# A change to a kernel

A Trainium2 kernel in raw Bass. Each change is traced through the code before it is run; then its result is given, and at the end why.

## The inputs

From the reference program:

~~~python
D_MODEL = 1024
BATCH = 1
SEQ = 1024
DEPTH = 1
MLA_HEADS = 8
Q_LORA_RANK = 256
KV_LORA_RANK = 128
QK_NOPE_DIM = 64
QK_ROPE_DIM = 32
V_HEAD_DIM = 64
ROPE_THETA = 10000.0
Q_BLOCK = 128
SSM_GROUP = 16
SSM_GROUPS = 32
SSM_WIDTH = SSM_GROUP * SSM_GROUPS
SSM_STATE = 64
DT_MIN = 0.001
DT_MAX = 0.1
D_FF = 2816
FFN_RES = 0.5
EPS = 1e-6
N_BRANCH = 2
MAX_POS_OFFSET = 4096
OFF_CQ = 0
OFF_CKV = OFF_CQ + Q_LORA_RANK
OFF_KR = OFF_CKV + KV_LORA_RANK
OFF_U = OFF_KR + QK_ROPE_DIM
OFF_GA = OFF_U + SSM_WIDTH
OFF_GS = OFF_GA + D_MODEL
IN_PROJ = OFF_GS + D_MODEL
kernel_name = "hybrid_mla_s5_macaron_encoder"
~~~

The reference program's inputs, by name, type and shape:

~~~text
x: float32 [1, 1024, 1024]
positions: int32 [1, 1024]
ffn1_norm: float32 [1, 1024]
ffn1_w_gate: float32 [1, 1024, 2816]
ffn1_w_up: float32 [1, 1024, 2816]
ffn1_w_down: float32 [1, 2816, 1024]
mix_norm: float32 [1, 1024]
w_in: float32 [1, 1024, 2976]
q_norm: float32 [1, 256]
w_uq: float32 [1, 256, 768]
kv_norm: float32 [1, 128]
w_ukv: float32 [1, 128, 1024]
w_o_attn: float32 [1, 512, 1024]
ssm_lambda_re: float32 [1, 2, 32, 64]
ssm_lambda_im: float32 [1, 2, 32, 64]
ssm_log_dt: float32 [1, 2, 32]
ssm_b_re: float32 [1, 2, 32, 64, 16]
ssm_b_im: float32 [1, 2, 32, 64, 16]
ssm_c_re: float32 [1, 2, 32, 16, 64]
ssm_c_im: float32 [1, 2, 32, 16, 64]
ssm_d: float32 [1, 512]
w_glu: float32 [1, 512, 1024]
b_glu: float32 [1, 1024]
w_o_ssm: float32 [1, 512, 1024]
w_out: float32 [1, 1024, 1024]
ffn2_norm: float32 [1, 1024]
ffn2_w_gate: float32 [1, 1024, 2816]
ffn2_w_up: float32 [1, 1024, 2816]
ffn2_w_down: float32 [1, 2816, 1024]
final_norm: float32 [1024]
~~~

## The kernel

This version passes the check below. Parts that the changes do not touch are left out, as marked.

~~~python
import math
from contextlib import ExitStack
import numpy as np
import concourse.bass as bass
from concourse import mybir
F32 = mybir.dt.float32
F32R = mybir.dt.float32r
I32 = mybir.dt.int32
ALU = mybir.AluOpType
ACT = mybir.ActivationFunctionType
AX = mybir.AxisListType
def two_pi_parts():
    rest, parts = 2 * math.pi, []
    for _ in range(3):
# ... lines 15 to 18 left out
P = 128
SEQ = 1024
D = 1024
F = 2816
ST = SEQ // P
KT = D // P
# ... lines 25 to 29 left out
def three_passes(pe, out, lhs_hi, lhs_lo, rhs_hi, rhs_lo, first, last):
    pe.matmul(out, lhs_hi, rhs_hi, start=first, stop=False)
    pe.matmul(out, lhs_hi, rhs_lo, start=False, stop=False)
    return pe.matmul(out, lhs_lo, rhs_hi, start=False, stop=last)
class Phase(ExitStack):
    def __init__(self, nc):
        super().__init__()
        self.taken = []
        def clear():
            if self.taken:
                nc.clear_and_free_semaphores(self.taken)
                nc.all_engine_barrier()
        self.callback(clear)
def semaphores(nc, ctx, tag):
    def sem(name):
        ctx.taken.append(nc.alloc_semaphore(f"{tag}_{name}"))
        return ctx.taken[-1]
    return sem
class Chain:
    def __init__(self, eng, s, n=0):
        self.eng, self.s, self.n = eng, s, n
# ... lines 51 to 61 left out
def reduce_angle(link, ang, turns, tmp, quarter):
    dve = link.eng
    link(dve.tensor_scalar(turns, ang, 1.0 / (2 * math.pi), quarter, ALU.mult, ALU.add))
    link(dve.tensor_scalar(turns, turns, ROUND, None, ALU.add))
    link(dve.tensor_scalar(turns, turns, ROUND, None, ALU.subtract))
    for part in TWO_PI_PARTS:
        link(dve.scalar_tensor_tensor(out=ang, in0=turns, scalar=-part, in1=ang, op0=ALU.mult, op1=ALU.add))
    if quarter:
# ... lines 70 to 110 stand in the diff
            pe.wait_ge(self.read[n % 2], n // 2)
# ... lines 112 to 118 stand in the diff
    def __init__(self, nc, ctx, tag, jobs, lhs, psum):
        sb = lambda n, s, d=F32: ctx.enter_context(nc.sbuf_tensor(f"{tag}_{n}", s, d))
        sem = semaphores(nc, ctx, tag)
        self.jobs, self.lhs, self.psum = jobs, lhs, psum
        self.raw = [sb(f"raw{i}", [P, HALF]) for i in range(2)]
        self.hi = sb("hi", [P, 2, HALF], F32R)
        self.lo = sb("lo", [P, 2, HALF], F32R)
        self.raw_in = [sem(f"raw_in{i}") for i in range(2)]
        self.hi_done, self.lo_done, self.k_done, self.mm_done, self.read = (sem(n) for n in ("hi_done", "lo_done", "k_done", "mm_done", "read"))
    def units(self):
        return [(j, k) for j in range(len(self.jobs)) for k in range(self.jobs[j][0].shape[0] // P)]
    def load(self, sp, n):
        units = self.units()
        w, parts, width = self.jobs[units[n][0]]
        k = units[n][1]
        if n >= 2:
            sp.wait_ge(self.lo_done, n - 1)
        for at, cols in parts:
            sp.dma_start(self.raw[n % 2][:, at:at + cols.stop - cols.start], w[k * P:(k + 1) * P, cols]).then_inc(self.raw_in[n % 2], 16)
# ... lines 138 to 140 left out
    def high(self, act, n):
        units = self.units()
        if n >= len(units):
            return
        width = self.jobs[units[n][0]][2]
        act.wait_ge(self.raw_in[n % 2], self.arrived(n))
        if n >= 2:
            act.wait_ge(self.k_done, n - 1)
        act.copy(self.hi[:, n % 2, 0:width], self.raw[n % 2][:, 0:width]).then_inc(self.hi_done, 1)
    def low(self, eng, n):
        units = self.units()
        if n >= len(units):
            return
        width = self.jobs[units[n][0]][2]
        eng.wait_ge(self.hi_done, n + 1)
        if n >= 2:
            eng.wait_ge(self.k_done, n - 1)
        eng.tensor_tensor(self.lo[:, n % 2, 0:width], self.raw[n % 2][:, 0:width], self.hi[:, n % 2, 0:width].bitcast(F32), ALU.subtract).then_inc(self.lo_done, 1)
    def products(self, pe, only=None):
        units = self.units()
        for n, (j, k) in enumerate(units):
# ... lines 162 to 164 left out
            last = k == w.shape[0] // P - 1
            pe.wait_ge(self.lo_done, n + 1)
            for m in range(ST):
                if k == 0 and j:
                    pe.wait_ge(self.read, (j - 1) * ST + m + 1)
                hi, lo = self.lhs(j, k, m)
                mm = three_passes(pe, self.psum[:, m, 0:width], hi, lo, self.hi[:, n % 2, 0:width], self.lo[:, n % 2, 0:width], k == 0, last)
                if m == ST - 1:
                    mm.then_inc(self.k_done, 1)
                elif last:
                    mm.then_inc(self.mm_done, 1)
    def wait_bank(self, eng, j, m):
        if m < ST - 1:
            eng.wait_ge(self.mm_done, j * (ST - 1) + m + 1)
        else:
            eng.wait_ge(self.k_done, sum(1 for u in self.units() if u[0] <= j))
class Norm:
    def __init__(self, nc, ctx, tag, gain, rows, ident, nT_hi, nT_lo, psum):
        sb = lambda n, s, d=F32: ctx.enter_context(nc.sbuf_tensor(f"{tag}_{n}", s, d))
        sem = semaphores(nc, ctx, tag)
        self.gain, self.rows, self.ident = gain, rows, ident
        self.hi, self.lo, self.psum = nT_hi, nT_lo, psum
        self.gb = sb("gb", [P, D])
        self.xn = sb("xn", [P, 2, D])
        self.stat = sb("stat", [P, 5, ST])
        self.s_gain, self.s_sq, self.s_var, self.s_sqrt, self.s_rstd = map(sem, ("gain", "sq", "var", "sqrt", "rstd"))
        self.s_xn, self.s_tr, self.s_hi, self.s_lo = map(sem, ("xn", "tr", "nhi", "nlo"))
    def load(self, sp):
        sp.dma_start(self.gb[:], self.gain.rearrange("(a d) -> a d", a=1).broadcast_to([P, D])).then_inc(self.s_gain, 16)
# ... lines 194 to 215 left out
    def dve_low(self, dve, m):
        sl = slice(m * P, (m + 1) * P)
        dve.wait_ge(self.s_hi, m + 1)
        ps = self.psum[:, 2 * (m % 4):2 * (m % 4) + 2, :].rearrange("p a (k s) -> p (a k) s", s=P)
        dve.tensor_tensor(self.lo[:, :, sl], ps, self.hi[:, :, sl].bitcast(F32), ALU.subtract).then_inc(self.s_lo, 1)
# ... lines 221 to 227 left out
    def act_high(self, act):
        for m in range(ST):
            act.wait_ge(self.s_tr, m + 1)
            ps = self.psum[:, 2 * (m % 4):2 * (m % 4) + 2, :].rearrange("p a (k s) -> p (a k) s", s=P)
            act.copy(self.hi[:, :, m * P:(m + 1) * P], ps).then_inc(self.s_hi, 1)
# ... lines 233 to 242 left out
def ffn_phase(nc, tag, gain, w_gate, w_up, w_down, rows, ident, psum, x=None, finish=None):
    NP = F // (2 * P)
    with Phase(nc) as ctx:
        sb = lambda n, s, d=F32: ctx.enter_context(nc.sbuf_tensor(f"{tag}_{n}", s, d))
        sem = semaphores(nc, ctx, tag)
# ... lines 248 to 250 left out
        raw = [sb(f"raw{i}", [P, D]) for i in range(3)]
# ... lines 252 to 259 left out
        raw_in = [sem(f"raw_in{i}") for i in range(3)]
# ... lines 261 to 266 left out
        ps = lambda slot, half: psum[:, 2 * slot + half, :]
# ... lines 268 to 275 left out
        def _(sp):
# ... lines 277 to 280 left out
            def unit(n, slot, src, third):
                if not isinstance(n, int) or n >= 3:
                    sp.wait_ge(w_lo_done, n - 2)
                sp.dma_start(raw[slot][:] if len(src.shape) == 2 else raw[slot][:].rearrange("p (k f) -> p k f", k=KT), src).then_inc(raw_in[slot], 16)
# ... lines 285 to 292 left out
            slot0 = 0
            for t in range(2):
                gu(0, t, 0)
            slot0, slotd = 4 % 3, (4 + 4) % 3
# ... lines 297 to 302 left out
        def split_high(act, slot, n3, dst):
            act.wait_ge(raw_in[slot], n3 * 16)
            act.copy(dst, raw[slot][:]).then_inc(w_hi_done, 1)
        def split_low(dve, slot, n, dst, hi):
            dve.wait_ge(w_hi_done, n + 1)
            dve.tensor_tensor(dst, raw[slot][:], hi.bitcast(F32), ALU.subtract).then_inc(w_lo_done, 1)
        @block.scalar
        def _(act):
# ... lines 311 to 316 left out
            def pair(p, par, first=False, last=False):
                for t in range(2):
# ... lines 319 to 335 left out
                    act.copy(hT_hi[:, par, t, :], h[:, t, :]).then_inc(h_hi_done, 1)
# ... lines 337 to 348 left out
        def _(dve):
# ... lines 350 to 358 left out
            def pair(p, par, first=False, last=False):
                base = p * 6 + 4
                for t in range(2):
                    def low(j):
                        if not last:
                            dve.wait_ge(gu_done, p * 4 + 2 * t + 1 + j)
                            u = 2 * t + j
                            split_low(dve, (u + 4) % 3, base + u, w_lo[:, t, j, :], w_hi[:, t, j, :])
                    low(0)
# ... lines 368 to 370 left out
                    low(1)
                    dve.wait_ge(h_hi_done, p * 2 + t + 1)
                    dve.tensor_tensor(hT_lo[:, par, t, :], h[:, t, :], hT_hi[:, par, t, :].bitcast(F32), ALU.subtract).then_inc(h_lo_done, 1)
# ... lines 374 to 388 left out
        def _(pe):
            norm.pe(pe)
            pe.wait_ge(norm.s_lo, ST)
            def gate_up(p):
                for t in range(2):
                    for j in range(2):
# ... lines 395 to 401 left out
                        for half in range(2):
                            for k in range(KT):
                                mm = three_passes(pe, ps(2 * t + j, half), w_hi[:, t, j, k * P:(k + 1) * P], w_lo[:, t, j, k * P:(k + 1) * P],
                                                  nT_hi[:, k, half * HALF:(half + 1) * HALF], nT_lo[:, k, half * HALF:(half + 1) * HALF],
                                                  k == 0, k == KT - 1)
                        mm.then_inc(gu_done, 1)
            def down(q, par, last=False):
                pe.wait_ge(h_lo_done, q * 2 + 2)
                pe.wait_ge(w_lo_done, q * 6 + 10 if not last else 4 + 6 * (NP - 1) + 2)
                for m in range(ST):
# ... lines 412 to 417 left out
                    for half in range(2):
                        for t in range(2):
                            mm = three_passes(pe, ps(m % 4, half), hT_hi[:, par, t, m * P:(m + 1) * P], hT_lo[:, par, t, m * P:(m + 1) * P],
                                              d_hi[:, t, half * HALF:(half + 1) * HALF], d_lo[:, t, half * HALF:(half + 1) * HALF],
                                              t == 0, t == 1)
                    mm.then_inc(down_tile, 1)
# ... lines 424 to 442 left out
GROUPS, STATE, SG = 32, 64, 16
T = P // SG
CH = SEQ // T
WIDTH = GROUPS * SG
SLOTS = 2 * T - 1
QR, KVR, NOPE, ROPE, VH, HEADS = 256, 128, 64, 32, 64, 8
OFF_CKV = QR
OFF_KR = OFF_CKV + KVR
OFF_U = OFF_KR + ROPE
# ... lines 452 to 458 stand in the diff
    sb = lambda n, s, d=F32: ctx.enter_context(nc.sbuf_tensor(f"{tag}_{n}", s, d))
    return sb, semaphores(nc, ctx, tag)
def project_phase(nc, w, rows, ident, psum, nT_hi, nT_lo, u, kept, latent_rows):
    with Phase(nc) as ctx:
        sb, sem = tools(nc, ctx, "pj")
        zrow = sb("zrow", [P, ST, ZW])
        norm = Norm(nc, ctx, "pjn", w["mix_norm"][0], rows, ident, nT_hi, nT_lo, psum)
        w_in = w["w_in"][0]
        half = ROPE // 2
        latent = [(0, slice(0, OFF_U)), (OFF_U, slice(OFF_KR + half, OFF_U)), (OFF_U + half, slice(OFF_KR, OFF_KR + half))]
# ... lines 469 to 476 left out
        def _(sp):
            norm.load(sp)
            rp.load(sp, 0)
            rp.load(sp, 1)
            sp.dma_start(kept.rearrange("(m p) d -> p m d", p=P), rows[:]).then_inc(s_kept, 16)
            for n in range(2, NU):
                rp.load(sp, n)
# ... lines 484 to 488 left out
        def _(act):
            norm.act_squares(act, lambda e, m: None)
            norm.act_high(act)
            for j in range(2):
                for k in range(KT):
                    rp.high(act, j * KT + k)
                    if j == 1 and k == 1:
                        for m in range(ST):
                            rp.wait_bank(act, 0, m)
                            act.copy(zrow[:, m, :], psum[:, m, 0:ZW]).then_inc(rp.read, 1)
            for m in range(ST):
                rp.wait_bank(act, 1, m)
                act.copy(u[:, :, m, :], psum[:, m, :].rearrange("p (g i) -> p g i", i=SG)).then_inc(rp.read, 1)
        @block.vector
        def _(dve):
            norm.dve(dve)
            for n in range(NU):
                rp.low(dve, n)
# ... lines 507 to 511 left out
class Gates:
    def __init__(self, nc, ctx, tag, w_in, first, end, nT_hi, nT_lo, psum, gates, sig, room=None):
        sem = semaphores(nc, ctx, tag)
        self.gp = ColumnProduct(nc, ctx, tag, w_in, [OFF_GA + n * P for n in range(first, end)], nT_hi, nT_lo, psum, room=room)
        self.first, self.N, self.gates, self.sig = first, end - first, gates, sig
        self.out = [sem("out0"), sem("out1")]
    def sync(self, sp):
        gp = self.gp
        for n in range(self.N):
            if n + 2 < self.N:
                gp.load(sp, n + 2)
# ... lines 523 to 525 left out
        for i in range(2):
            sp.wait_ge(self.out[i], 16 * len(range(i, self.N, 2)))
    def sigmoid(self, act, n):
        gp = self.gp
        act.wait_ge(gp.mm_done, n + 1)
        if n >= 2:
            act.wait_ge(self.out[n % 2], 16 * (n // 2))
        act.activation(self.sig[:, n % 2, :].rearrange("p (a b) -> p a b", a=2), gp.ps[n % 2], ACT.Sigmoid).then_inc(gp.read[n % 2], 1)
        gp.high(act, n + 2)
def ssm_setup_phase(nc, w, ident, psum, nT_hi, nT_lo, gates, E_mat, C_mat, lam8, Bb, C0, tmp):
    with Phase(nc) as ctx:
        sb, sem = tools(nc, ctx, "sa")
# ... lines 538 to 546 left out
        X = [e.rearrange("p g (t i) -> p g t i", i=SG) for e in E_mat]
        side = Gates(nc, ctx, "g1", w["w_in"][0], 0, GATES_BESIDE_SETUP, nT_hi, nT_lo, psum, gates, sig)
# ... lines 549 to 553 left out
        def _(sp):
            side.gp.load(sp, 0)
            for c, a in enumerate((w["ssm_lambda_re"], w["ssm_lambda_im"])):
                sp.dma_start(lam_raw[:, c, :].rearrange("g (d p) -> g d p", d=2), a[0].rearrange("d g p -> g d p")).then_inc(s["lam"], 16)
            for d in range(2):
                h = slice(64 * d, 64 * d + 64)
                sp.dma_start(ldt[h, :], w["ssm_log_dt"][0, d:d + 1, :].broadcast_to([64, GROUPS])).then_inc(s_ldt, 16)
                for c, a in enumerate((w["ssm_b_re"], w["ssm_b_im"])):
# ... lines 562 to 567 left out
        def _(pe):
            pe.wait_ge(s["lam"], 32)
            for c in range(2):
                mm = pe.transpose(psum[:, 4, c * GROUPS:(c + 1) * GROUPS], lam_raw[:, c, :], ident[0:GROUPS, 0:GROUPS])
            mm.then_inc(s["tr"], 1)
            pe.wait_ge(s["c"], 64)
            for c in range(2):
                for b in range(4):
                    mm = pe.transpose(psum[:, 5 + c, b * P:(b + 1) * P], c_raw[:, c, b, :], ident[:])
                mm.then_inc(s["tr"], 1)
            def turn(c):
# ... lines 579 to 581 left out
                for q in range(8 * c, 8 * c + 8):
                    if q >= 4:
                        pe.wait_ge(s["xe"], q - 3)
                    for g in range(4):
                        mm = pe.transpose(psum[:, 4 + q % 4, g * P:(g + 1) * P], X[c][:, q % 8 * 4 + g, :, :].rearrange("p t i -> p (t i)"), ident[:])
                    mm.then_inc(s["xt"], 1)
# ... lines 588 to 592 left out
        def _(act):
            side.gp.high(act, 0)
            act.wait_ge(s["tr"], 1)
            act.copy(lam[:], psum[:, 4, 0:2 * GROUPS].rearrange("p (c g) -> p c g", c=2)).then_inc(s["mag"], 1)
# ... lines 597 to 602 left out
            act.copy(C0[:, 0].rearrange("p g i -> p (g i)"), psum[:, 5, :]).then_inc(s_negc, 1)
# ... lines 604 to 606 left out
            for n in range(side.N):
                side.sigmoid(act, n)
                if n in TURN_AFTER:
                    c = TURN_AFTER.index(n)
                    for q in range(8 * c, 8 * c + 8):
                        g0 = q % 8 * 4
                        act.wait_ge(s["xt"], q + 1)
                        act.copy(E_mat[c][:, g0:g0 + 4, :], psum[:, 4 + q % 4, :].rearrange("p (g s) -> p g s", g=4)).then_inc(s["xe"], 1)
# ... lines 615 to 702 left out
def ssm_phase(nc, w, rows, rows_at, ident, psum, nT_hi, nT_lo, u, gates, C_mat):
    with ExitStack() as ctx:
        sb = lambda n, s: ctx.enter_context(nc.sbuf_tensor(f"ss_{n}", s, F32))
# ... lines 706 to 712 left out
        UT = common[:].rearrange("p (g c) -> p g c", g=GROUPS)
        with ExitStack() as inner:
            M = inner.enter_context(nc.sbuf_tensor("ss_M", [P, GROUPS, P], F32))
# ... lines 716 to 726 left out
def chunk_matrices(nc, ctx, psum, M, C_mat, Bb, C0, rest):
    sb, sem = tools(nc, ctx, "sc")
# ... lines 729 to 732 left out
    with nc.Block() as block:
        @block.tensor
        def _(pe):
            cm = lambda c, g, t0, t1: C_mat[c][:, g, t0:t1, :].rearrange("p t i -> p (t i)")
            pe.wait_ge(s_bz, 2)
            for g in range(GROUPS):
# ... lines 739 to 742 left out
                for a, b, lhs, rhs in ((0, T - 1, lambda c: Bz[:, 1, c, g, :], lambda c: cm(c, g, 1, T)),
                                       (T - 1, T, lambda c: Bb[:, c, g, :], lambda c: C0[:, c, g, :]),
                                       (T, SLOTS, lambda c: Bz[:, 0, c, g, :], lambda c: cm(c, g, 0, T - 1))):
                    for c in range(2):
                        mm = pe.matmul(out[:, a * SG:b * SG], lhs(c), rhs(c), start=c == 0, stop=c == 1)
                if g % 2:
                    mm.then_inc(s_mm, 1)
        @block.scalar
        def _(act):
            for q in range(GROUPS // 2):
                act.wait_ge(s_mm, q + 1)
                act.copy(kern[:, 2 * q:2 * q + 2, :], psum[0:SG, q % 8, :].rearrange("p (g x) -> p g x", g=2)[:, :, 0:SLOTS * SG]).then_inc(s_cp, 1)
# ... lines 755 to 769 left out
def within_chunks(nc, ctx, w, ident, psum, u, M, UT):
    sb, sem = tools(nc, ctx, "sw")
# ... lines 772 to 774 left out
    with nc.Block() as block:
# ... lines 776 to 779 left out
        def _(pe):
            def inside(q):
# ... lines 782 to 784 left out
                for g in range(4 * q, 4 * q + 4):
                    mm = pe.matmul(psum[:, q % 4, g % 4 * P:(g % 4 + 1) * P], UT[:, g, :], M[:, g, :], start=True, stop=True)
                mm.then_inc(s_y, 1)
            for q in range(NQ):
                if q >= 4:
                    pe.wait_ge(s_utc, q - 3)
                for g in range(4):
                    mm = pe.transpose(psum[:, 4 + q % 4, g * P:(g + 1) * P], u[:, 4 * q + g, :, :].rearrange("p t i -> p (t i)"), ident[:])
                mm.then_inc(s_ut, 1)
# ... lines 794 to 797 left out
        def _(act):
            for q in range(NQ):
                act.wait_ge(s_ut, q + 1)
                act.copy(UT[:, 4 * q:4 * q + 4, :], psum[:, 4 + q % 4, :].rearrange("p (g c) -> p g c", g=4)).then_inc(s_utc, 1)
# ... lines 802 to 811 left out
def scan_chunks(nc, ctx, w, rows, rows_at, psum, nT_hi, nT_lo, gates, E_mat, UT, lam8, H):
    sb, sem = tools(nc, ctx, "sd")
    prod = sb("prod", [P, 2, 2, GROUPS])
    s_e, s_ec, s_mul, s_sum, s_scan = map(sem, ("e", "e_cp", "mul", "sum", "scan"))
    side = Gates(nc, ctx, "g2", w["w_in"][0], GATES_BESIDE_SETUP, 2 * D // P, nT_hi, nT_lo, psum, gates, rows[:, 4:6, :], rows_at)
    NQ = 2 * GROUPS // 4
    with nc.Block() as block:
        @block.sync
        def _(sp):
            side.gp.load(sp, 0)
            side.gp.load(sp, 1)
            side.sync(sp)
        @block.tensor
        def _(pe):
            for q in range(NQ):
# ... lines 827 to 829 left out
                for g in range(4):
                    mm = pe.matmul(psum[:, 4 + q % 4, g * P:(g + 1) * P], E_mat[c][:, g0 + g, :], UT[:, g0 + g, :], start=True, stop=True)
                mm.then_inc(s_e, 1)
            for n in range(side.N):
                side.gp.product(pe, n)
        @block.scalar
        def _(act):
            for q in range(NQ):
                c, g0 = q // 8, q % 8 * 4
                act.wait_ge(s_e, q + 1)
                ps = psum[:, 4 + q % 4, :].rearrange("p (g c) -> p c g", g=4)
                act.copy(H[0:64, 1:CH + 1, c, g0:g0 + 4], ps[0:64]).then_inc(s_ec, 1)
                act.copy(H[64:128, CH:0:-1, c, g0:g0 + 4], ps[64:128]).then_inc(s_ec, 1)
            side.gp.high(act, 0)
            side.gp.high(act, 1)
            for n in range(side.N):
                side.sigmoid(act, n)
        @block.gpsimd
        def _(pool):
            for n in range(side.N):
                side.gp.low(pool, n)
# ... lines 851 to 862 left out
def chunk_outputs(nc, ctx, psum, u, y, H, Hn, C_mat):
    sb, sem = tools(nc, ctx, "se")
    s_fw, s_bw, s_y, s_sum = map(sem, ("forward", "backward", "y", "y_sum"))
    with nc.Block() as block:
        @block.tensor
        def _(pe):
            for q in range(GROUPS // 4):
                pe.wait_ge(s_fw, q // 2 * 2 + 2)
                pe.wait_ge(s_bw, q // 2 * 2 + 2)
                for g in range(4 * q, 4 * q + 4):
                    for c in range(2):
                        mm = pe.matmul(psum[:, q, g % 4 * P:(g % 4 + 1) * P], Hn[c][:, g, :], C_mat[c][:, g].rearrange("p t i -> p (t i)"), start=c == 0, stop=c == 1)
                mm.then_inc(s_y, 1)
# ... lines 876 to 890 left out
        def _(act):
            for b in range(GROUPS // 8):
                for c in range(2):
                    act.copy(Hn[c][0:64, 8 * b:8 * b + 8, :].rearrange("p g c -> p c g"), H[0:64, 0:CH, c, 8 * b:8 * b + 8]).then_inc(s_fw, 1)
            for b in range(GROUPS // 8):
                act.wait_ge(s_sum, 2 * b + 2)
                act.activation(u[:, 8 * b:8 * b + 8].rearrange("p g t i -> p (g t i)"), y[:, 8 * b:8 * b + 8, :].rearrange("p a b -> p (a b)"), ACT.Gelu_apprx_tanh)
def glu_phase(nc, w, rows, ident, psum, y, gates, partial, kept):
    with Phase(nc) as ctx:
        sb, sem = tools(nc, ctx, "gl")
        NB = WIDTH // P
        yT_hi, yT_lo = sb("yT_hi", [P, NB, SEQ], F32R), sb("yT_lo", [P, NB, SEQ], F32R)
        sT_hi, sT_lo = sb("sT_hi", [P, NB, SEQ], F32R), sb("sT_lo", [P, NB, SEQ], F32R)
        bias = sb("bias", [P, 2 * NB])
# ... lines 905 to 912 stand in the diff
        two = lambda ap: ap.rearrange("p (a b) -> p a b", a=2)
        NT = 2 * NB
        yb = y[:].rearrange("p g t i -> p (g t i)").rearrange("p (b t c) -> p b t c", b=NB, t=T)
        dest = lambda a, b, tq: a[:, b, :].rearrange("p (c t) -> p t c", t=T)[:, 4 * tq:4 * tq + 4, :]
        bank = lambda n: psum[:, 4 + n % 4, :].rearrange("p (t c) -> p t c", t=4)
        @block.sync
        def _(sp):
            sp.dma_start(bias[:], w["b_glu"][0].rearrange("(n p) -> p n", p=P), allow_slow_non_contiguous=True).then_inc(s_b, 16)
            for n in range(glu.N):
# ... lines 922 to 933 stand in the diff
                sp.dma_start(partial[n * P:(n + 1) * P, :], out[:, n % 2, :]).then_inc(s_o[n % 2], 16)
            for i in range(2):
                sp.wait_ge(s_o[i], 16 * KT // 2)
            sp.wait_ge(s_kept, 16)
        @block.tensor
        def _(pe):
            for n in range(NT):
                b, tq = n // 2, n % 2
                if n >= 4:
                    pe.wait_ge(s_lo, n - 3)
                for t in range(4):
                    mm = pe.transpose(psum[:, 4 + n % 4, t * P:(t + 1) * P], yb[:, b, 4 * tq + t, :], ident[:])
                mm.then_inc(s_t, 1)
            pe.wait_ge(s_lo, NT)
            for n in range(glu.N):
                glu.product(pe, n)
            pe.wait_ge(s_vlo, NB)
            for n in range(KT):
                wos.product(pe, n)
        @block.scalar
# ... lines 954 to 959 stand in the diff
            act.wait_ge(s_b, 16)
            for b in range(NB):
                act.wait_ge(glu.mm_done, 2 * b + 1)
# ... lines 963 to 980 stand in the diff
            dve.wait_ge(s_b, 16)
            for b in range(NB):
                dve.wait_ge(glu.mm_done, 2 * b + 2)
                dve.wait_ge(glu.read[0], b + 1)
                if b >= 2:
# ... lines 986 to 1004 stand in the diff
        NL = 3
        lT_hi, lT_lo = sb("lT_hi", [P, NL, SEQ], F32R), sb("lT_lo", [P, NL, SEQ], F32R)
        krT = sb("krT", [P, SEQ])
        trig = sb("trig", [P, SEQ])
        with Phase(nc) as inner:
            latents(nc, inner, w, ident, psum, latent_rows, lT_hi, lT_lo, krT, trig)
        head_loop(nc, ctx, w, ident, psum, lT_hi, lT_lo, krT, trig, aT_hi, aT_lo)
def latents(nc, ctx, w, ident, psum, latent_rows, lT_hi, lT_lo, krT, trig):
    sb, sem = tools(nc, ctx, "la")
# ... lines 1014 to 1020 left out
    s_gb, s_pos, s_cst, s_sq, s_var, s_sqrt, s_link, s_zn, s_tr, s_hi, s_lo, s_ang, s_kr, s_sgn = map(
        sem, ("gb", "pos", "cst", "sq", "var", "sqrt", "link", "zn", "tr", "hi", "lo", "ang", "kr", "sgn"))
    Rp = slice(64, 128)
    bank = lambda m: psum[:, m, 0:3 * P].rearrange("p (k s) -> p k s", k=3)
    with nc.Block() as block:
# ... lines 1026 to 1034 left out
        def _(act):
# ... lines 1036 to 1043 left out
            for m in range(ST):
                act.wait_ge(s_tr, m + 1)
                act.copy(krT[Rp, m * P:(m + 1) * P], psum[Rp, m, 3 * P:4 * P])
                act.copy(lT_hi[:, :, m * P:(m + 1) * P], bank(m)).then_inc(s_hi, 1)
        @block.vector
        def _(dve):
            link = Chain(dve, s_link)
            def low(m):
                sl = slice(m * P, (m + 1) * P)
                dve.wait_ge(s_hi, m + 1)
                dve.tensor_tensor(lT_lo[:, :, sl], bank(m), lT_hi[:, :, sl].bitcast(F32), ALU.subtract)
# ... lines 1055 to 1058 left out
            C, S = slice(64, 96), slice(96, 128)
            reduce_angle(link, ang[C], turns[C], None, 0.25)
            reduce_angle(link, ang[S], turns[S], None, 0.0)
            dve.sem_inc(s_ang, 1)
            dve.wait_ge(s_sq, 2 * ST)
            for j, n in enumerate((QR, KVR)):
# ... lines 1065 to 1069 left out
            def row(m):
                if m >= 2:
                    dve.wait_ge(s_tr, m - 1)
                for j, sl in enumerate((slice(0, QR), slice(QR, QR + KVR))):
                    dve.scalar_tensor_tensor(out=zn[:, m % 2, sl], in0=zrow[:, m, sl], scalar=stat[:, 3, j, m:m + 1], in1=gb[:, sl],
                                             op0=ALU.mult, op1=ALU.mult).then_inc(s_zn, 1)
            for m in range(ST):
                row(m)
                if m:
                    low(m - 1)
            low(ST - 1)
            dve.wait_ge(s_sgn, 1)
            dve.tensor_scalar(trig[S], trig[S], cst[S, 1:2], None, ALU.mult)
# ... lines 1083 to 1090 left out
def head_loop(nc, ctx, w, ident, psum, lT_hi, lT_lo, krT, trig, aT_hi, aT_lo):
    sb, sem = tools(nc, ctx, "hd")
    KD = NOPE + ROPE
    raw = sb("raw", [P, 3, P])
# ... lines 1095 to 1107 left out
    names = "kr_rot raw_in w_hi w_lo proj proj_act proj_dve rot q_sum q_hi q_lo kr kr_hi kr_lo scores mx nmx exp inv diag ones tr tr_hi tr_lo pv spread av av_hi av_lo".split()
# ... lines 1109 to 1111 left out
    C, S = slice(64, 96), slice(96, 128)
# ... lines 1113 to 1134 left out
    def _(sp):
        def load(n):
            if not isinstance(n, int) or n > 0:
                sp.wait_ge(s["w_lo"], n)
            nq = n * KD
            sp.dma_start(raw[:, 0:2, 0:KD], w_uq[:, :, bass.ds(nq, KD)]).then_inc(s["raw_in"], 16)
            sp.dma_start(raw[:, 0:2, KD:KD + half_r], w_uq[:, :, bass.ds(nq + NOPE + half_r, half_r)]).then_inc(s["raw_in"], 16)
            sp.dma_start(raw[:, 0:2, KD + half_r:P], w_uq[:, :, bass.ds(nq + NOPE, half_r)]).then_inc(s["raw_in"], 16)
            sp.dma_start(raw[:, 2, :], w_ukv[:, bass.ds(n * P, P)]).then_inc(s["raw_in"], 16)
# ... lines 1144 to 1146 left out
    def proj_mm(pe, n, x, par):
# ... lines 1148 to 1153 left out
        if x < 2:
            for k in range(2):
                mm = three_passes(pe, bank, w_hi[:, k, :], w_lo[:, k, :], lT_hi[:, k, hs(x)], lT_lo[:, k, hs(x)], k == 0, k == 1)
        elif x < 4:
            mm = three_passes(pe, bank[0:NOPE], w_hi[:, 2, 0:NOPE], w_lo[:, 2, 0:NOPE], lT_hi[:, 2, hs(x - 2)], lT_lo[:, 2, hs(x - 2)], True, True)
        else:
            for m in range(ST):
                sl = slice(m * P, (m + 1) * P)
                mm = three_passes(pe, bank[:, m * VH:(m + 1) * VH], lT_hi[:, 2, sl], lT_lo[:, 2, sl],
                                  w_hi[:, 2, NOPE:], w_lo[:, 2, NOPE:], True, True)
        mm.then_inc(s["proj"], 1)
    def scores(pe, h, qt, par):
# ... lines 1166 to 1171 left out
        for half in range(2):
            mm = three_passes(pe, psum[:, 2 * (qt % 2) + half, :], QT_hi[0:KD, par, qt * P:(qt + 1) * P], QT_lo[0:KD, par, qt * P:(qt + 1) * P],
                              KT_hi[0:KD, par, hs(half)], KT_lo[0:KD, par, hs(half)], True, True)
        mm.then_inc(s["scores"], 1)
# ... lines 1176 to 1183 left out
    def values(pe, jj, j, par):
# ... lines 1185 to 1190 left out
        for k in range(ST):
            mm = three_passes(pe, pv_out, V_hi[:, par, k, :], V_lo[:, par, k, :], PT_hi[:, j % 2, k, :], PT_lo[:, j % 2, k, :], k == 0, k == ST - 1)
        mm.then_inc(s["pv"], 1)
    @block.tensor
    def _(pe):
# ... lines 1196 to 1209 left out
        N = HEADS * ST
# ... lines 1211 to 1215 left out
    def _(act):
        def split(n):
            act.wait_ge(s["raw_in"], n * 64 + 64)
            if not isinstance(n, int) or n > 0:
                act.wait_ge(s["proj"], n * 5)
            act.copy(w_hi[:], raw[:]).then_inc(s["w_hi"], 1)
        def project(n, x, par):
            act.wait_ge(s["proj"], n * 5 + x + 1)
            if x < 2:
                if not (isinstance(n, int) and n == 0):
                    act.wait_ge(s["q_lo"], n * 2 + x - 1)
                act.copy(qf[0:NOPE, x, :], bank[0:NOPE]).then_inc(s["proj_act"], 1)
            elif x < 4:
                if not (isinstance(n, int) and n < 2):
                    act.wait_ge(s["scores"], n * 8 - 8)
                act.copy(KT_hi[0:NOPE, par, hs(x - 2)], bank[0:NOPE]).then_inc(s["proj_act"], 1)
            else:
                if not (isinstance(n, int) and n < 2):
                    act.wait_ge(s["pv"], n * 4 - 4)
                act.copy(V_hi[:, par], bank.rearrange("p (m v) -> p m v", m=ST)).then_inc(s["proj_act"], 1)
        def queries(n, x, par):
# ... lines 1237 to 1240 left out
            act.copy(QT_hi[0:KD, par, hs(x)], qf[0:KD, x, :]).then_inc(s["q_hi"], 1)
        def turned(g, qt, jj):
            if qt % 2 == 0 and not (isinstance(jj, int) and jj < 2):
                act.wait_ge(s["pv"], jj - 1)
            for b in range(2):
                act.wait_ge(s["tr"], g * 2 + b + 1)
                act.copy(pt(PT_hi, qt, b), tbank(b)).then_inc(s["tr_hi"], 1)
# ... lines 1248 to 1255 left out
        def spread_out(jj):
# ... lines 1257 to 1259 left out
            act.copy(spread[:], inv_out).then_inc(s["spread"], 1)
        def attended(jj, j, hpar, hq):
            rows = slice(hpar * VH, (hpar + 1) * VH)
            act.wait_ge(s["av"], jj + 1)
            act.copy(aT_hi[rows, bass.ds(hq, 1), j * 256:(j + 1) * 256].rearrange("p a q -> p (a q)"), att[rows, j % 2, :]).then_inc(s["av_hi"], 1)
        split(0)
        act.wait_ge(s["kr"], 1)
        for par in range(2):
            act.copy(KT_hi[C, par, :], krT[C, :]).then_inc(s["kr_hi"], 1)
# ... lines 1269 to 1291 left out
        N = HEADS * ST
# ... lines 1293 to 1299 left out
    def _(dve):
        def split(n):
            dve.wait_ge(s["w_hi"], n + 1)
            dve.tensor_tensor(w_lo[:], raw[:], w_hi[:].bitcast(F32), ALU.subtract).then_inc(s["w_lo"], 1)
        def project(n, x, par):
            dve.wait_ge(s["proj"], n * 5 + x + 1)
            if x < 2:
# ... lines 1307 to 1309 left out
                dve.tensor_tensor(rot[C, x, :], bank[S], trig[S, hs(x)], ALU.mult).then_inc(s["rot"], 1)
                dve.tensor_tensor(qf[C, x, :], bank[C], trig[C, hs(x)], ALU.mult).then_inc(s["proj_dve"], 1)
            else:
                dve.wait_ge(s["proj_act"], n * 5 + x + 1)
                if x < 4:
                    dve.tensor_tensor(KT_lo[0:NOPE, par, hs(x - 2)], bank[0:NOPE], KT_hi[0:NOPE, par, hs(x - 2)].bitcast(F32), ALU.subtract).then_inc(s["proj_dve"], 1)
                else:
                    dve.tensor_tensor(V_lo[:, par].rearrange("p m v -> p (m v)"), bank, V_hi[:, par].rearrange("p m v -> p (m v)").bitcast(F32), ALU.subtract).then_inc(s["proj_dve"], 1)
# ... lines 1318 to 1325 left out
        def turned(g, qt):
            for b in range(2):
                dve.wait_ge(s["tr_hi"], g * 2 + b + 1)
                dve.tensor_tensor(pt(PT_lo, qt, b), tbank(b), pt(PT_hi, qt, b).bitcast(F32), ALU.subtract).then_inc(s["tr_lo"], 1)
# ... lines 1330 to 1342 left out
        dve.tensor_tensor(prob[C, 0, :], krT[S], trig[S], ALU.mult).then_inc(s["kr_rot"], 1)
# ... lines 1344 to 1346 left out
        for par in range(2):
            dve.wait_ge(s["kr_hi"], par + 1)
            dve.tensor_tensor(KT_lo[C, par, :], krT[C, :], KT_hi[C, par, :].bitcast(F32), ALU.subtract).then_inc(s["kr_lo"], 1)
# ... lines 1350 to 1369 left out
        N = HEADS * ST
        inverse(N - 1, ST - 1)
        turned(N - 2, ST - 2)
        attended(N // 2 - 2, 2, 1, HEADS // 2 - 1)
        turned(N - 1, ST - 1)
        attended(N // 2 - 1, 3, 1, HEADS // 2 - 1)
    @block.gpsimd
    def _(pool):
        def queries(n, x, par):
# ... lines 1379 to 1388 left out
            pool.tensor_tensor(QT_lo[0:KD, par, hs(x)], qf[0:KD, x, :], QT_hi[0:KD, par, hs(x)].bitcast(F32), ALU.subtract).then_inc(s["q_lo"], 1)
# ... lines 1390 to 1394 left out
        def attended(jj, j, hpar, hq, g):
# ... lines 1396 to 1399 left out
            pool.tensor_tensor(dst(aT_lo), att[rows, j % 2, :], dst(aT_hi).bitcast(F32), ALU.subtract).then_inc(s["av_lo"], 1)
# ... lines 1401 to 1414 left out
        heads(head)(pool)
        N = HEADS * ST
        pool.wait_ge(s["av_lo"], N // 2 - 2)
        diagonal(N - 1, ST - 1, N // 2 - 1)
        attended(N // 2 - 2, 2, 1, HEADS // 2 - 1, N - 1)
        attended(N // 2 - 1, 3, 1, HEADS // 2 - 1, N - 1)
def merge_phase(nc, w, psum, rows, aT_hi, aT_lo, gates, partial):
    with Phase(nc) as ctx:
# ... lines 1423 to 1429 stand in the diff
        s_g, s_p = [sem("g0"), sem("g1")], [sem("p0"), sem("p1")]
        s_sum, s_hi, s_lo = sem("sum"), sem("hi"), sem("lo")
        NU = len(rp.units())
        two = lambda ap: ap.rearrange("p (a b) -> p a b", a=2)
        block = ctx.enter_context(nc.Block())
        def add(dve, j, m):
            rp.wait_bank(dve, j, m)
            sl = slice(j * HALF, (j + 1) * HALF)
# ... lines 1438 to 1457 stand in the diff
                rp.high(act, n)
        @block.vector
# ... lines 1460 to 1472 stand in the diff
                dve.wait_ge(s_hi, n + 1)
                dve.tensor_tensor(mT_lo[:, n, :], val[:, n % 2, :], mT_hi[:, n, :].bitcast(F32), ALU.subtract).then_inc(s_lo, 1)
            for j in range(2):
                for k in range(KT):
                    rp.low(dve, j * KT + k)
                    if j and k == 1:
                        for m in range(ST):
                            add(dve, 0, m)
# ... lines 1481 to 1483 left out
        def _(pe):
            for n in range(KT):
                woa.product(pe, n)
            pe.wait_ge(s_lo, KT)
# ... lines 1488 to 1490 left out
        sb, sem = tools(nc, ctx, "fi")
# ... lines 1492 to 1516 left out
def build(nc, w, out):
    gates = nc.dram_tensor("gates", [2 * D, SEQ], F32, kind="Internal").ap()
# ... lines 1519 to 1521 left out
    with ExitStack() as ctx:
        rows_at = -(-nc.sbuf_base // 32) * 32
        rows = ctx.enter_context(nc.sbuf_tensor("rows", [P, ST, D], F32))
        ident = ctx.enter_context(nc.sbuf_tensor("ident", [P, P], F32))
        psum = ctx.enter_context(nc.psum_tensor("psum", [P, 8, HALF], F32))
        make_ident(nc, ident, ctx.enter_context(nc.semaphore("ident_done")))
        ffn_phase(nc, "f1", w["ffn1_norm"][0], w["ffn1_w_gate"][0], w["ffn1_w_up"][0], w["ffn1_w_down"][0], rows, ident, psum, x=w["x"][0])
        with ExitStack() as outer:
            u = outer.enter_context(nc.sbuf_tensor("u", [P, GROUPS, T, SG], F32))
            with ExitStack() as inner:
                C_mat = [inner.enter_context(nc.sbuf_tensor(f"C_mat{c}", [P, GROUPS, T, SG], F32)) for c in range(2)]
                nT_hi, nT_lo = (inner.enter_context(nc.sbuf_tensor(n, [P, KT, SEQ], F32R)) for n in ("nT_hi", "nT_lo"))
# ... lines 1534 to 1536 left out
        with ExitStack() as outer:
            aT_hi, aT_lo = (outer.enter_context(nc.sbuf_tensor(n, [P, HEADS // 2, SEQ], F32R)) for n in ("aT_hi", "aT_lo"))
            attention_phase(nc, w, ident, psum, latent_rows, aT_hi, aT_lo)
            merge_phase(nc, w, psum, rows, aT_hi, aT_lo, gates, partial)
        ffn_phase(nc, "f2", w["ffn2_norm"][0], w["ffn2_w_gate"][0], w["ffn2_w_up"][0], w["ffn2_w_down"][0], rows, ident, psum)
        final_phase(nc, w, psum, rows, out)
INPUTS = ["x", "positions", "ffn1_norm", "ffn1_w_gate", "ffn1_w_up", "ffn1_w_down", "mix_norm", "w_in", "q_norm", "w_uq", "kv_norm",
          "w_ukv", "w_o_attn", "ssm_lambda_re", "ssm_lambda_im", "ssm_log_dt", "ssm_b_re", "ssm_b_im", "ssm_c_re", "ssm_c_im",
          "ssm_d", "w_glu", "b_glu", "w_o_ssm", "w_out", "ffn2_norm", "ffn2_w_gate", "ffn2_w_up", "ffn2_w_down", "final_norm"]
def rope_const():
    half = ROPE // 2
    freq = (np.float32(10000.0) ** (-np.arange(0, ROPE, 2, dtype=np.float32) / np.float32(ROPE))).astype(np.float32)
    sign = np.ones(P, np.float32)
    sign[P - ROPE:P - half] = -1.0
    return np.stack([np.tile(freq, P // half), sign], axis=1)
def kernel(**inputs):
# ... lines 1553 to 1557 left out
    w = {name: nc.dram_tensor(name, a.shape, mybir.dt.from_np(a.dtype), kind="ExternalInput").ap() for name, a in arrays.items()}
# ... lines 1559 to 1562 left out
~~~

## The check

Each version is built for the chip and then run in the instruction-level simulator with its race detector on. The run must end, and the outputs must be finite and agree with the reference within bounds. A version can fail by a data race, a semaphore race, a deadlock, NaN or inf, wrong values, a read of memory that it has not written, or a refusal by the build. The simulator fills memory that was never written with NaN and refuses most reads of bytes that still belong to an earlier tile.

## Change 1, to the kernel above

~~~diff
--- before.py
+++ after.py
@@ -70,41 +70,43 @@
         link(dve.tensor_scalar(ang, ang, math.pi / 2, None, ALU.add))
     link(dve.tensor_scalar(ang, ang, PI_DOWN, -PI_DOWN, ALU.min, ALU.max))
 class ColumnProduct:
-    def __init__(self, nc, ctx, tag, w, tiles, rhs_hi, rhs_lo, psum, slot0=0, room=None):
+    def __init__(self, nc, ctx, tag, w, tiles, rhs_hi, rhs_lo, psum, slot0=0, room=None, S=2):
         sb = lambda n, s, d=F32: ctx.enter_context(nc.sbuf_tensor(f"{tag}_{n}", s, d))
         sem = semaphores(nc, ctx, tag)
-        self.K = w.shape[0] // P
+        self.K, self.S = w.shape[0] // P, S
         self.w, self.tiles, self.N = w.rearrange("(k p) f -> p k f", p=P), tiles, len(tiles)
         self.rhs_hi, self.rhs_lo = rhs_hi, rhs_lo
-        self.raw = [sb(f"raw{i}", [P, self.K, P]) for i in range(2)]
+        self.raw = [sb(f"raw{i}", [P, self.K, P]) for i in range(S)]
         if room is None:
-            self.hi = sb("hi", [P, 2, self.K, P], F32R)
-            self.lo = sb("lo", [P, 2, self.K, P], F32R)
+            self.hi = sb("hi", [P, S, self.K, P], F32R)
+            self.lo = sb("lo", [P, S, self.K, P], F32R)
         else:
-            size = 2 * self.K * P * 4
-            self.hi, self.lo = (nc.alloc_sbuf_tensor_at(f"{tag}_{n}", [P, 2, self.K, P], F32R, offset=room + i * size) for i, n in enumerate(("hi", "lo")))
+            size = S * self.K * P * 4
+            self.hi, self.lo = (nc.alloc_sbuf_tensor_at(f"{tag}_{n}", [P, S, self.K, P], F32R, offset=room + i * size) for i, n in enumerate(("hi", "lo")))
         self.ps = [psum[:, slot0 + 2 * i:slot0 + 2 * i + 2, :] for i in range(2)]
-        self.raw_in = [sem(f"raw_in{i}") for i in range(2)]
+        self.raw_in = [sem(f"raw_in{i}") for i in range(S)]
         self.hi_done, self.lo_done, self.mm_done = sem("hi_done"), sem("lo_done"), sem("mm_done")
         self.read = [sem(f"read{i}") for i in range(2)]
     def load(self, sp, n):
-        if n >= 2:
-            sp.wait_ge(self.lo_done, n - 1)
-        sp.dma_start(self.raw[n % 2][:], self.w[:, :, self.tiles[n]:self.tiles[n] + P]).then_inc(self.raw_in[n % 2], 16)
+        if n >= self.N:
+            return
+        if n >= self.S:
+            sp.wait_ge(self.lo_done, n - self.S + 1)
+        sp.dma_start(self.raw[n % self.S][:], self.w[:, :, self.tiles[n]:self.tiles[n] + P]).then_inc(self.raw_in[n % self.S], 16)
     def high(self, act, n):
         if n >= self.N:
             return
-        act.wait_ge(self.raw_in[n % 2], 16 * (n // 2 + 1))
-        if n >= 2:
-            act.wait_ge(self.mm_done, n - 1)
-        act.copy(self.hi[:, n % 2], self.raw[n % 2][:]).then_inc(self.hi_done, 1)
+        act.wait_ge(self.raw_in[n % self.S], 16 * (n // self.S + 1))
+        if n >= self.S:
+            act.wait_ge(self.mm_done, n - self.S + 1)
+        act.copy(self.hi[:, n % self.S], self.raw[n % self.S][:]).then_inc(self.hi_done, 1)
     def low(self, dve, n):
         if n >= self.N:
             return
         dve.wait_ge(self.hi_done, n + 1)
-        if n >= 2:
-            dve.wait_ge(self.mm_done, n - 1)
-        dve.tensor_tensor(self.lo[:, n % 2], self.raw[n % 2][:], self.hi[:, n % 2].bitcast(F32), ALU.subtract).then_inc(self.lo_done, 1)
+        if n >= self.S:
+            dve.wait_ge(self.mm_done, n - self.S + 1)
+        dve.tensor_tensor(self.lo[:, n % self.S], self.raw[n % self.S][:], self.hi[:, n % self.S].bitcast(F32), ALU.subtract).then_inc(self.lo_done, 1)
     def product(self, pe, n):
         pe.wait_ge(self.lo_done, n + 1)
         if n >= 2:
@@ -112,7 +114,7 @@
         for half in range(2):
             sl = slice(half * HALF, (half + 1) * HALF)
             for k in range(self.K):
-                mm = three_passes(pe, self.ps[n % 2][:, half, :], self.hi[:, n % 2, k, :], self.lo[:, n % 2, k, :],
+                mm = three_passes(pe, self.ps[n % 2][:, half, :], self.hi[:, n % self.S, k, :], self.lo[:, n % self.S, k, :],
                                   self.rhs_hi[:, k, sl], self.rhs_lo[:, k, sl], k == 0, k == self.K - 1)
         mm.then_inc(self.mm_done, 1)
 class RowProduct:
@@ -452,7 +454,7 @@
 OFF_GA = OFF_U + WIDTH
 OFF_GS = OFF_GA + D
 ZW = OFF_KR + 2 * ROPE
-GATES_BESIDE_SETUP = 7
+GATES_BESIDE_SETUP = 6
 TURN_AFTER = (3, 4)
 SCALE = (NOPE + ROPE) ** -0.5
 def tools(nc, ctx, tag):
@@ -905,8 +907,8 @@
         sig, val = sb("sig", [P, SEQ]), sb("val", [P, 2, SEQ])
         gate, out = sb("gate", [P, 2, SEQ]), sb("out", [P, 2, SEQ])
         order = [c for b in range(NB) for c in (WIDTH + b * P, b * P)]
-        glu = ColumnProduct(nc, ctx, "glu", w["w_glu"][0], order, yT_hi, yT_lo, psum)
-        wos = ColumnProduct(nc, ctx, "wos", w["w_o_ssm"][0], [n * P for n in range(KT)], sT_hi, sT_lo, psum, 4)
+        glu = ColumnProduct(nc, ctx, "glu", w["w_glu"][0], order, yT_hi, yT_lo, psum, S=3)
+        wos = ColumnProduct(nc, ctx, "wos", w["w_o_ssm"][0], [n * P for n in range(KT)], sT_hi, sT_lo, psum, 4, S=3)
         s_b, s_t, s_hi, s_lo, s_sig, s_vhi, s_vlo = map(sem, ("b", "t", "yhi", "ylo", "sig", "vhi", "vlo"))
         s_g, s_o, s_kept = [sem("g0"), sem("g1")], [sem("o0"), sem("o1")], sem("kept")
         block = ctx.enter_context(nc.Block())
@@ -922,12 +924,12 @@
                 glu.load(sp, n)
                 if n == 3:
                     sp.dma_start(rows[:], kept.rearrange("(m p) d -> p m d", p=P)).then_inc(s_kept, 16)
+            for n in range(3):
+                wos.load(sp, n)
             for n in range(2):
-                wos.load(sp, n)
                 sp.dma_start(gate[:, n, :], gates[D + n * P:D + (n + 1) * P, :]).then_inc(s_g[n], 16)
             for n in range(KT):
-                if n + 2 < KT:
-                    wos.load(sp, n + 2)
+                wos.load(sp, n + 3)
                 sp.wait_ge(wos.read[n % 2], n // 2 + 1)
                 if n + 2 < KT:
                     sp.dma_start(gate[:, n % 2, :], gates[D + (n + 2) * P:D + (n + 3) * P, :]).then_inc(s_g[n % 2], 16)
@@ -954,6 +956,7 @@
         def _(act):
             glu.high(act, 0)
             glu.high(act, 1)
+            glu.high(act, 2)
             for n in range(NT):
                 act.wait_ge(s_t, n + 1)
                 act.copy(dest(yT_hi, n // 2, n % 2), bank(n)).then_inc(s_hi, 1)
@@ -963,18 +966,20 @@
                 if b:
                     act.wait_ge(glu.read[1], b)
                 act.activation(two(sig[:]), glu.ps[0], ACT.Sigmoid, bias=bias[:, NB + b:NB + b + 1]).then_inc(glu.read[0], 1)
-                glu.high(act, 2 * b + 2)
+                glu.high(act, 2 * b + 3)
                 act.wait_ge(glu.read[1], b + 1)
                 act.copy(sT_hi[:, b, :], val[:, b % 2, :]).then_inc(s_vhi, 1)
-                glu.high(act, 2 * b + 3)
+                glu.high(act, 2 * b + 4)
             wos.high(act, 0)
             wos.high(act, 1)
+            wos.high(act, 2)
             for n in range(KT):
-                wos.high(act, n + 2)
+                wos.high(act, n + 3)
         @block.vector
         def _(dve):
             glu.low(dve, 0)
             glu.low(dve, 1)
+            glu.low(dve, 2)
             for n in range(NT):
                 dve.wait_ge(s_hi, n + 1)
                 dve.tensor_tensor(dest(yT_lo, n // 2, n % 2), bank(n), dest(yT_hi, n // 2, n % 2).bitcast(F32), ALU.subtract).then_inc(s_lo, 1)
@@ -986,19 +991,20 @@
                     dve.wait_ge(s_vlo, b - 1)
                 dve.scalar_tensor_tensor(out=two(val[:, b % 2, :]), in0=glu.ps[1], scalar=bias[:, b:b + 1], in1=two(sig[:]),
                                          op0=ALU.add, op1=ALU.mult).then_inc(glu.read[1], 1)
-                glu.low(dve, 2 * b + 2)
+                glu.low(dve, 2 * b + 3)
                 dve.wait_ge(s_vhi, b + 1)
                 dve.tensor_tensor(sT_lo[:, b, :], val[:, b % 2, :], sT_hi[:, b, :].bitcast(F32), ALU.subtract).then_inc(s_vlo, 1)
-                glu.low(dve, 2 * b + 3)
+                glu.low(dve, 2 * b + 4)
             wos.low(dve, 0)
             wos.low(dve, 1)
+            wos.low(dve, 2)
             for n in range(KT):
                 dve.wait_ge(wos.mm_done, n + 1)
                 dve.wait_ge(s_g[n % 2], 16 * (n // 2 + 1))
                 if n >= 2:
                     dve.wait_ge(s_o[n % 2], 16 * (n // 2))
                 dve.tensor_tensor(two(out[:, n % 2, :]), wos.ps[n % 2], two(gate[:, n % 2, :]), ALU.mult).then_inc(wos.read[n % 2], 1)
-                wos.low(dve, n + 2)
+                wos.low(dve, n + 3)
 def attention_phase(nc, w, ident, psum, latent_rows, aT_hi, aT_lo):
     with Phase(nc) as ctx:
         sb, sem = tools(nc, ctx, "at")
@@ -1423,7 +1429,7 @@
         sb, sem = tools(nc, ctx, "mg")
         mT_hi, mT_lo = sb("mT_hi", [P, KT, SEQ], F32R), sb("mT_lo", [P, KT, SEQ], F32R)
         gate, part, val = sb("gate", [P, 2, SEQ]), sb("part", [P, 2, SEQ]), sb("val", [P, 2, SEQ])
-        woa = ColumnProduct(nc, ctx, "woa", w["w_o_attn"][0], [n * P for n in range(KT)], aT_hi, aT_lo, psum)
+        woa = ColumnProduct(nc, ctx, "woa", w["w_o_attn"][0], [n * P for n in range(KT)], aT_hi, aT_lo, psum, S=3)
         lhs = lambda j, k, m: (mT_hi[:, k, m * P:(m + 1) * P], mT_lo[:, k, m * P:(m + 1) * P])
         w_out = w["w_out"][0]
         rp = RowProduct(nc, ctx, "wo", [(w_out, [(0, slice(j * HALF, (j + 1) * HALF))], HALF) for j in range(2)], lhs, psum)
@@ -1438,20 +1444,23 @@
             dve.tensor_tensor(rows[:, m, sl], psum[:, m, :], rows[:, m, sl], ALU.add).then_inc(rp.read, 1)
         @block.sync
         def _(sp):
+            for n in range(3):
+                woa.load(sp, n)
             for n in range(KT):
-                woa.load(sp, n)
                 if n >= 2:
                     sp.wait_ge(s_sum, n - 1)
                 sp.dma_start(gate[:, n % 2, :], gates[n * P:(n + 1) * P, :]).then_inc(s_g[n % 2], 16)
                 sp.dma_start(part[:, n % 2, :], partial[n * P:(n + 1) * P, :]).then_inc(s_p[n % 2], 16)
+                woa.load(sp, n + 3)
             for n in range(NU):
                 rp.load(sp, n)
         @block.scalar
         def _(act):
             woa.high(act, 0)
             woa.high(act, 1)
+            woa.high(act, 2)
             for n in range(KT):
-                woa.high(act, n + 2)
+                woa.high(act, n + 3)
                 act.wait_ge(s_sum, n + 1)
                 act.copy(mT_hi[:, n, :], val[:, n % 2, :]).then_inc(s_hi, 1)
             for n in range(NU):
@@ -1460,13 +1469,14 @@
         def _(dve):
             woa.low(dve, 0)
             woa.low(dve, 1)
+            woa.low(dve, 2)
             for n in range(KT):
                 dve.wait_ge(woa.mm_done, n + 1)
                 dve.wait_ge(s_g[n % 2], 16 * (n // 2 + 1))
                 if n >= 2:
                     dve.wait_ge(s_lo, n - 1)
                 dve.tensor_tensor(two(val[:, n % 2, :]), woa.ps[n % 2], two(gate[:, n % 2, :]), ALU.mult).then_inc(woa.read[n % 2], 1)
-                woa.low(dve, n + 2)
+                woa.low(dve, n + 3)
                 dve.wait_ge(woa.read[n % 2], n // 2 + 1)
                 dve.wait_ge(s_p[n % 2], 16 * (n // 2 + 1))
                 dve.tensor_tensor(val[:, n % 2, :], val[:, n % 2, :], part[:, n % 2, :], ALU.add).then_inc(s_sum, 1)
~~~

### Trace

1. The diff, hunk by hunk.
 - `ColumnProduct.__init__`: new `S=2`; `raw`, `hi`, `lo` and `raw_in` get S slots; `ps` and `read` stay at two.
 - `load`, `high`, `low`: slot `n % self.S`, waits `n - self.S + 1`; `load` returns for `n >= self.N`.
 - `product`: `hi`/`lo` slot `n % self.S`.
 - `GATES_BESIDE_SETUP` 7 to 6.
 - `glu_phase`: `glu` and `wos` with S=3; SP, ACT and DVE prefetch one tile further.
 - `merge_phase`: `woa` with S=3; loads, highs and lows moved to `n + 3`.

2. Slot reuse inside the class, S=3. Can `load(3)` overwrite `raw[0]` while tile 0 is still read? It waits `lo_done >= 1`, so `low(0)` has finished, and `low(0)` itself waited `hi_done >= 1`, so `high(0)` has too. `load(5)` waits `lo_done >= 3`, which covers tile 2; `load(7)` waits `lo_done >= 5`, tile 4, slot 1. Each reuse is ordered by the right count.

3. Can one `raw_in[i]` have two DMAs in flight, the hazard the Trainium skill's DMA page describes for a shared semaphore? `raw_in[0]` serves tiles 0, 3 and 6. `high(3)` waits `16 * (3 // 3 + 1)` = 32, `high(6)` waits 48. `load(3)` is issued only after `low(0)`, which follows `high(0)`'s wait for 16. So never two at once, and each multiple is met by one DMA.

4. `hi[:, 0]` rewritten by `high(3)`: it waits `mm_done >= 1`, so product 0 has finished reading, and product 0 waited `lo_done >= 1`, so `low(0)` no longer reads that slot. `low(3)` waits `hi_done >= 4` and `mm_done >= 1` before rewriting `lo[:, 0]`. Tile 7: `mm_done >= 5`, tile 4, slot 1. Product n reads `n % self.S`, the slot the writers use. `ps[n % 2]` and `read[n % 2]` keep period two, with `wait_ge(self.read[n % 2], n // 2)` unchanged. Ordered.

5. The constant 6. Setup side takes tiles 0 to 5, scan side 6 to 15: `2 * D // P` is 16, so N is 10 and all 16 gate tiles are still produced. `TURN_AFTER` is (3, 4), both below 6, so ACT still reaches both turns. `Gates.sync` ends on `16 * len(range(i, self.N, 2))`: 48 each for N=6, 80 each for N=10. `room` with S=2 is 2·8·128·4 = 8192 bytes for each of `hi` and `lo`, 16 KiB together, `rows[:, 0:4]`; `sig` is `rows[:, 4:6]`. No overlap. The PE loop of setup and the setup's lows are in left-out lines; nothing printed ties them to 7.

6. `glu` indices: N = 8, K = 4. ACT does highs 0, 1, 2 up front, then 2b+3 and 2b+4: b=0 gives 3, 4; b=1 gives 5, 6; b=2 gives 7 and 8, the latter returning; b=3 returns twice. DVE lows follow the same order, so `hi_done` and `lo_done` count tiles in sequence.

7. Does `glu` stall? Products 0 and 1 need lows 0 and 1 (up front) and `s_lo >= NT`. ACT b=0 waits `mm_done >= 1`, emits the sigmoid (`read[0]` = 1), then `high(3)` needs `raw_in[0] >= 32` and `mm_done >= 1`. SP's `load(3)` needs only `lo_done >= 1`. ACT's wait for `read[1] >= 1` comes after `high(3)`, and DVE emits that `read[1]` before `low(3)`. `low(3)` needs `hi_done >= 4`: already queued on ACT ahead of its wait. Then ACT copies `sT_hi`, DVE subtracts, `high(4)` needs `mm_done >= 2`, and `low(4)` needs `hi_done >= 5`. Product 4 needs `lo_done >= 5` and `read[0] >= 2`, given by ACT at b=1. At b=1, `mm_done >= 3` needs product 2: low 2 up front and `read[0] >= 1`. Last trip, b=3: products 6 and 7 need lows 6 (issued at b=1) and 7 (at b=2). No cycle.

8. SP in `glu_phase`: `glu.load(7)` waits `lo_done >= 5`, met at DVE b=0, so the three `wos.load` calls are reached early; they have no wait since n < S. In the loop, trip 0 issues `wos.load(3)` after `lo_done >= 1`; trip 3 issues tile 6 after `lo_done >= 4`; trips 5 to 7 return. DVE trip 0: `mm_done >= 1`, multiply, `low(3)` needs ACT `high(3)`, which needs `load(3)` and `mm_done >= 1`. SP's `lo_done >= 4` at trip 3 rests on `low(3)` from DVE trip 0. DVE trip 2 needs `s_o[0] >= 16`, from SP trip 0 after `read[0] >= 1`. It advances; tile 7 is highed at ACT trip 4.

9. Does early wos work touch busy memory? `raw`, `hi` and `lo` of `wos` are own tensors. `wos.product` still waits `s_vlo >= NB`, and banks 4 to 7 were released by `s_lo >= NT`. Closed.

10. `merge_phase`: SP loads 0, 1, 2, then trip 0 sends gate and part, and `load(3)` waits `lo_done >= 1`. Trip 2 waits `s_sum >= 1`, then `load(5)` waits `lo_done >= 3`, up front. Is there a circle between SP's `s_sum` wait and the lows? DVE trip n does `low(n+3)` before its add; that needs ACT `high(n+3)` in ACT trip n (after `s_sum >= n`, from DVE trip n-1) and SP trip n's load, which waits `s_sum >= n-1` and `lo_done >= n+1`, i.e. `low(n)` from DVE trip n-3. Everything points backwards. For n=4: `load(7)`, `s_sum >= 3`, `lo_done >= 5`. Last trips return.

11. `gate[:, n % 2]` in merge is still refilled only after `s_sum >= n-1`, so the multiply and add of n-2 are done. `rp` starts after `s_lo >= KT`, as the unchanged line says.

12. Space, per partition. `glu_phase`: rows 32, ident 0.5, u 16, yT 32, sT 32, sig/val/gate/out 28, glu 18, wos 18: about 176.5 KiB. `merge_phase`: rows and ident 32.5, aT 32, mT 64, buffers 24, woa 18, rp 12: about 182.5 KiB. Both lie well below the roughly 208 KiB the Trainium skill's SBUF page gives as usable. One more semaphore per product with S=3 is small.

13. The riskiest new access is `load(n + 3)` rewriting a slot three tiles old; `sp.wait_ge(self.lo_done, n - self.S + 1)` closes it. No fault was found on the printed lines; the remaining doubt is the hidden setup code that consumes six gate tiles. The forecast is a pass.

Verdict before the run: it passes the check (chance of passing: 90 in 100).

### Result

The version passed the check.

## Why change 1 passed

A near version deadlocked:

~~~text
DeadlockException: Deadlock detected!
simulate(): machine quiescent with 5 timeline(s) still parked — deadlock:
  Core 0: SP waits for DVE, DVE waits for ACT, ACT waits for SP.
  The program has branches, so an instruction said to be still to come may never run.
  Core 0: SP is stuck at I-11867 (DMACopy, kernel.py:1449): mg_sum (Sem120) is 0 and must be >= 1. DVE I-12025 (TensorTensor, kernel.py:1478) would add 1, but comes 3 instructions after I-12021, where DVE is stuck; 7 more instructions would add to it.
[cut]
~~~

From that version to this one:

~~~diff
--- before.py
+++ after.py
@@ -925,10 +925,10 @@
                 if n == 3:
                     sp.dma_start(rows[:], kept.rearrange("(m p) d -> p m d", p=P)).then_inc(s_kept, 16)
+            for n in range(3):
+                wos.load(sp, n)
             for n in range(2):
-                wos.load(sp, n)
                 sp.dma_start(gate[:, n, :], gates[D + n * P:D + (n + 1) * P, :]).then_inc(s_g[n], 16)
             for n in range(KT):
-                if n + 2 < KT:
-                    wos.load(sp, n + 2)
+                wos.load(sp, n + 3)
                 sp.wait_ge(wos.read[n % 2], n // 2 + 1)
                 if n + 2 < KT:
@@ -973,6 +973,7 @@
             wos.high(act, 0)
             wos.high(act, 1)
+            wos.high(act, 2)
             for n in range(KT):
-                wos.high(act, n + 2)
+                wos.high(act, n + 3)
         @block.vector
         def _(dve):
@@ -997,4 +998,5 @@
             wos.low(dve, 0)
             wos.low(dve, 1)
+            wos.low(dve, 2)
             for n in range(KT):
                 dve.wait_ge(wos.mm_done, n + 1)
@@ -1003,5 +1005,5 @@
                     dve.wait_ge(s_o[n % 2], 16 * (n // 2))
                 dve.tensor_tensor(two(out[:, n % 2, :]), wos.ps[n % 2], two(gate[:, n % 2, :]), ALU.mult).then_inc(wos.read[n % 2], 1)
-                wos.low(dve, n + 2)
+                wos.low(dve, n + 3)
 def attention_phase(nc, w, ident, psum, latent_rows, aT_hi, aT_lo):
     with Phase(nc) as ctx:
@@ -1443,10 +1445,12 @@
         @block.sync
         def _(sp):
+            for n in range(3):
+                woa.load(sp, n)
             for n in range(KT):
-                woa.load(sp, n)
                 if n >= 2:
                     sp.wait_ge(s_sum, n - 1)
                 sp.dma_start(gate[:, n % 2, :], gates[n * P:(n + 1) * P, :]).then_inc(s_g[n % 2], 16)
                 sp.dma_start(part[:, n % 2, :], partial[n * P:(n + 1) * P, :]).then_inc(s_p[n % 2], 16)
+                woa.load(sp, n + 3)
             for n in range(NU):
                 rp.load(sp, n)
~~~

The place most easily broken is `merge_phase`, where SP refills both the weight slots and `gate`/`part`. DVE trip n runs `woa.low(dve, n + 3)` before the add that raises `s_sum`. So `s_sum` reaches 1 only after `low(3)`, which needs `high(3)`, which needs `load(3)`.

Here SP issues loads 0 to 2 up front, and trip 0 ends with `woa.load(sp, n + 3)`, which waits only for `lo_done >= 1`. Tile 3 is therefore requested before trip 2's `sp.wait_ge(s_sum, n - 1)`. In general the load for DVE trip n stands behind `s_sum >= n - 1` and `lo_done >= n + 1`, both raised earlier on DVE: `s_sum` by earlier trips, `lo_done` by the lows up front for n < 3 and by earlier trips after that.

The near version kept `woa.load(sp, n)` at the head of trip n, so `load(3)` came in trip 3, behind trip 2's wait for `s_sum >= 1`. The message shows that circle: SP waits for DVE (`mg_sum` is 0 and must be >= 1), DVE for ACT, ACT for SP. I-12021, three instructions before the add I-12025, is likely `low(3)`. The rule comes from the code: a queue is in order, so a load must not follow a wait that depends on that load.

The older kernel also loaded at the head of trip n, but its trip 0 needed only `low(2)`, and `load(2)` stands before trip 2's wait.

On a chip. No chip run of this version is shown, and a pass in the simulator leaves that open.

The trace in hindsight. The forecast was right. Step 10 decided it: it asked whether SP's `s_sum` wait and the lows form a circle, placed `low(n+3)` before the add, and counted `s_sum >= n-1` and `lo_done >= n+1`, which recount correctly.

Step 11 is false in "`rp` starts after `s_lo >= KT`": that wait is PE's; `rp.load` follows SP's own loop and `rp.high` follows ACT's, after `s_sum >= 8`. The slip harms nothing, since `rp` has its own buffers.

Step 5 left open the setup lines that consume six gate tiles, which are not printed; the pass settles that for the simulator.

To carry over. When a prefetch is deepened by one tile, check on the loading queue that each load is issued before any wait whose increment comes, on the consuming engine, after the consumer of that load.
